# A change to a kernel

A Trainium2 kernel in raw Bass. Each change is traced through the code before it is run; then its result is given, and at the end why.

## The inputs

From the reference program:

~~~python
D_MODEL = 1024
BATCH = 1
SEQ = 512
DEPTH = 2
N_EVEN = (DEPTH + 1) // 2
N_ODD = DEPTH // 2
A_HEADS = 8
A_HEAD_DIM = 64
IDX_HEADS = 4
IDX_DIM = 64
TOPK_MAX = 256
Q_BLOCK = 128
B_HEADS = 4
B_DK = 64
B_DV = 128
GLA_RANK = 16
GLA_TAU = 16.0
GLA_CHUNK = 64
C_WIDTH = D_MODEL
CONV_WIDTH = 31
REL_BUCKETS = 32
REL_MAX_EXACT = 16
REL_MAX_DIST = 128
EPS = 1e-6
A_W = A_HEADS * A_HEAD_DIM
B_KW = B_HEADS * B_DK
B_VW = B_HEADS * B_DV
EVEN_SPLIT = [A_W, A_W, A_W, A_W,
              IDX_HEADS * IDX_DIM, IDX_DIM, IDX_HEADS,
              B_KW, B_KW, B_VW, B_VW, GLA_RANK]
EVEN_COLS = int(sum(EVEN_SPLIT))
ODD_SPLIT = [C_WIDTH, C_WIDTH, C_WIDTH]
ODD_COLS = int(sum(ODD_SPLIT))
MIX_W = A_W + B_VW
kernel_name = "hybrid_dsa_gla_conformer_block"
_drawn_inputs = setup_inputs
def setup_inputs(seed: int = 0) -> dict:
    key = jax.random.key(seed)
    ks = jax.random.split(key, 20)
    f32 = jnp.float32
    nrm = lambda k, shape, s: jax.random.normal(k, shape, f32) * s
    return {
        "x": nrm(ks[0], (BATCH, SEQ, D_MODEL), 1.0),
        "rel_bias": nrm(ks[1], (REL_BUCKETS, A_HEADS), 0.5),
        "norm_even": 1.0 + nrm(ks[2], (N_EVEN, D_MODEL), 0.02),
        "w_in_even": nrm(ks[3], (N_EVEN, D_MODEL, EVEN_COLS), D_MODEL ** -0.5),
        "w_gla_lr": nrm(ks[4], (N_EVEN, GLA_RANK, B_KW), GLA_RANK ** -0.5),
        "b_gla_lr": nrm(ks[5], (N_EVEN, B_KW), 0.1),
        "gla_norm": 1.0 + nrm(ks[6], (N_EVEN, B_DV), 0.02),
        "w_out_even": nrm(ks[7], (N_EVEN, MIX_W, D_MODEL), MIX_W ** -0.5),
        "norm_odd": 1.0 + nrm(ks[8], (N_ODD, D_MODEL), 0.02),
        "w_in_odd": nrm(ks[9], (N_ODD, D_MODEL, ODD_COLS), D_MODEL ** -0.5),
        "conv_w": nrm(ks[10], (N_ODD, CONV_WIDTH, C_WIDTH), CONV_WIDTH ** -0.5),
        "conv_b": nrm(ks[11], (N_ODD, C_WIDTH), 0.02),
        "conv_ln_g": 1.0 + nrm(ks[12], (N_ODD, C_WIDTH), 0.02),
        "conv_ln_b": nrm(ks[13], (N_ODD, C_WIDTH), 0.02),
        "w_out_odd": nrm(ks[14], (N_ODD, C_WIDTH, D_MODEL), C_WIDTH ** -0.5),
        "norm_f": 1.0 + nrm(ks[15], (D_MODEL,), 0.02),
    }
def setup_inputs(seed=0):
    import zlib
    import numpy as np
    out = dict(_drawn_inputs(seed))
    spreads = {}
    factors = {'norm_even': 2.949,
     'b_gla_lr': 2.97,
     'gla_norm': 6.568,
     'norm_odd': 6.336,
     'conv_b': 4.409,
     'conv_ln_g': 7.643,
     'conv_ln_b': 8.0,
     'norm_f': 2.864}
    for name, (base, spread) in spreads.items():
        noise = np.random.default_rng([zlib.crc32(name.encode()), seed]).standard_normal(out[name].shape)
        drawn = base * np.exp(spread * noise) if base else spread * noise
        out[name] = __import__('jax').numpy.asarray(drawn.astype(out[name].dtype))
    for name, factor in factors.items():
        out[name] = (out[name] * factor).astype(out[name].dtype)
    return out
~~~

## The kernel

This version passes the check below. Parts that the changes do not touch are left out, as marked.

~~~python
from contextlib import ExitStack
import concourse.bass as bass
from concourse import mybir
F32 = mybir.dt.float32
F32R = mybir.dt.float32r
BF16 = mybir.dt.bfloat16
I32 = mybir.dt.int32
U8 = mybir.dt.uint8
ALU = mybir.AluOpType
ACT = mybir.ActivationFunctionType
AX = mybir.AxisListType
P = 128
D = 1024
S = 512
KC = D // P
TB = S // P
EPS = 1e-6
AH, AD = 8, 64
IH, ID = 4, 64
BH, DK, DV = 4, 64, 128
RANK = 16
TAU = 16.0
TOPK = min(256, S // 4)
# ... lines 24 to 26 left out
NEG = -1.0e30
HIDDEN = -2.0e38
TAKEN = -3.0e38
C_QA, C_KA, C_VA, C_GA = 0, 512, 1024, 1536
C_QI = 2048
C_KI = C_QI + IH * ID
C_WI = C_KI + ID
C_QB = C_WI + IH
C_KB = C_QB + BH * DK
# ... lines 36 to 41 stand in the diff
    first = {}
    for d in range(S):
        if d < MAXEX:
            b = d
        else:
            b = min(NB - 1, MAXEX + int(math.log(d / MAXEX) / math.log(MAXD / MAXEX) * (NB - MAXEX) + 1e-6))
        first.setdefault(b, d)
    return [first[b] for b in range(NB)]
def plan_slots():
    a = lambda m, c: ("a", (0,), [(0, m, c, 256)])
# ... lines 52 to 58 stand in the diff
    s += b("e", C_VA, up) + b("e", C_GB, up) + b("e", C_GA, up)
    s += b("oe", 0, B_FIRST) + b("oe", 512, B_FIRST)
    vg = lambda c: ("a", (0,), [(0, "o", c * P, P), (P, "o", D + c * P, P)])
    gate = lambda n: a("o", 2 * D + n * 256)
# ... lines 63 to 65 left out
def hybrid_trunk(nc, x, rel_bias, norm_even, w_in_even, w_gla_lr, b_gla_lr, gla_norm, w_out_even,
# ... lines 67 to 69 left out
    WSRC = {"e": w_in_even[0], "oe": w_out_even[0], "o": w_in_odd[0], "oo": w_out_odd[0]}
    S_VB, S_QA, S_KA, S_VA, S_GB, S_GA, S_OE, S_ODD, S_OO = 4, 6, 8, 10, 12, 14, 16, 20, 32
    FIRST, evac_by = {}, []
    CHUNK, GATE = {}, {}
    for j, (kind, ks, pieces) in enumerate(SLOTS):
        if kind == "a":
            FIRST[j] = len(evac_by)
            if S_ODD <= j < S_OO:
                c0 = pieces[0][2]
                if c0 < D:
                    CHUNK[j] = c0 // P
                    evac_by += ["val", "act"]
                else:
# ... lines 83 to 89 stand in the diff
    def evacs_through(g, who):
        return sum(1 for e in evac_by[:g + 1] if e == who)
    raw_full, n_in = {}, [0, 0]
    for j, (_, ks, pieces) in enumerate(SLOTS):
# ... lines 94 to 96 left out
    with ctx:
        def sb(name, shape, dt=F32):
            return ctx.enter_context(nc.sbuf_tensor(name, shape, dt))
        def sem(name):
            return ctx.enter_context(nc.semaphore(name))
        w_raw = [sb(f"w_raw{i}", [P, 2048]) for i in range(2)]
        w_hi = [sb(f"w_hi{i}", [P, 2048], F32R) for i in range(3)]
        w_lo = [sb(f"w_lo{i}", [P, 2048], F32R) for i in range(3)]
        hT_hi = sb("hT_hi", [P, KC, S], F32R)
        hT_lo = sb("hT_lo", [P, KC, S], F32R)
        r_x = sb("r_x", [P, 4096])
        r_oa = sb("r_oa", [P, 2048])
        r_ob = sb("r_ob", [P, 2048])
        r_qa = sb("r_qa", [P, 2048])
        r_ka = sb("r_ka", [P, 2048])
        r_va = sb("r_va", [P, 2048])
        r_vb = sb("r_vb", [P, 2048])
        r_qkb = sb("r_qkb", [P, 2048])
        r_g = sb("r_g", [P, 4096])
        r_att = sb("r_att", [P, 2048])
        neg_mask = sb("neg_mask", [P, 1280], BF16)
        ident = sb("ident", [P, P])
        ident_bf = sb("ident_bf", [P, P], BF16)
        ones = sb("ones", [P, P])
        level_mask = sb("level_mask", [P, 6, P], U8)
        NROW = CW + 5
        pvec = sb("pvec", [P, KC, NROW])
# ... lines 124 to 131 stand in the diff
        ln_var = sb("ln_var", [P, TB])
        rstd = sb("rstd", [P, 16])
        minus_half = sb("minus_half", [P, 16])
        top8 = sb("top8", [P, 3, 8])
        row_max = sb("row_max", [P, TB * AH])
        neg_max = sb("neg_max", [P, TB * AH])
        row_sum = sb("row_sum", [P, TB * AH])
        row_inv = sb("row_inv", [P, TB * AH])
        chunk_decay = sb("chunk_decay", [P, 2, TB])
        state = sb("state", [P, TB, 2 * DV])
        x_t = r_x[:].rearrange("p (t d) -> p t d", t=TB)
        bias_tab = r_x[:].rearrange("p (h u) -> p h u", h=AH)
# ... lines 144 to 154 left out
        kiT = r_qa[:, 1024:1536]
        relu_b = [r_ka[:, 512 * i:512 * i + 512] for i in range(4)]
        score = {tb: r_va[:, o:o + P * (tb + 1)] for tb, o in ((1, 0), (2, 256), (3, 640))}
        MASK_AT = (0, 128, 384, 768)
# ... lines 159 to 170 left out
        bias_rev = r_vb[0:AH, 1024:1664]
# ... lines 172 to 192 left out
        bank = [ctx.enter_context(nc.psum_tensor(f"bank{i}", [P, 512], F32)) for i in range(8)]
        x_in = [sem(f"x_in{t}") for t in range(TB)]
        params_in = sem("params_in")
        rel_in = sem("rel_in")
        raw_in = [sem(f"raw_in{i}") for i in range(2)]
        table_in = sem("table_in")
# ... lines 199 to 203 left out
        hi_ready = sem("hi_ready")
        lo_ready = sem("lo_ready")
# ... lines 206 to 209 left out
        normed = sem("normed")
        params_T = sem("params_T")
        pvec_ready = sem("pvec_ready")
        rev_ready = sem("rev_ready")
        xor_ready = sem("xor_ready")
        hT_in_bank = sem("hT_in_bank")
        hT_hi_ready = sem("hT_hi_ready")
        hT_ready = sem("hT_ready")
        half_used = sem("half_used")
# ... lines 219 to 224 stand in the diff
        z_added = sem("z_added")
        softplus = sem("softplus")
        bsum_ready = sem("bsum_ready")
# ... lines 228 to 232 left out
        mask_ready = sem("mask_ready")
# ... lines 234 to 265 left out
        topk_step = sem("topk_step")
# ... lines 267 to 281 left out
        ITEM_NO = {it: n for n, it in enumerate(ITEMS)}
        FILLS = ["k0", "k1"] + [(lv, h) for lv in LEVELS for h in range(BH)] + [(0, h) for h in range(BH)]
        OB_FILLS = [f"ob{t}{par}" for t in range(TB) for par in range(2)]
        FILLS += ["kv0", "kv1", "kv2"] + OB_FILLS
        FILL_NO = {f: n for n, f in enumerate(FILLS)}
        FILL_AT = {}
        for s_, its in ITEM_STEP.items():
            for half, it in enumerate(its):
                FILL_AT[(s_, half if len(its) == 2 else 1)] = ["k0", "k1"] if it == "k" else [(it, h) for h in range(BH)]
        FILL_AT[(11, 0)] = [(0, h) for h in range(BH)] + ["kv0", "kv1", "kv2"]
        FILL_AT[(11, 1)] = OB_FILLS
        LAST_FILL = {"k": FILL_NO["k1"], **{lv: FILL_NO[(lv, BH - 1)] for lv in LEVELS}}
        NSTEP = TB * AH
# ... lines 295 to 301 stand in the diff
                eng.wait_ge(half_used, sum(1 for i in range(0, j + 1, 2) if SLOTS[i][0] == "b"))
        block = ctx.enter_context(nc.Block())
        @block.sync
        def _(sp):
            x_rows = x[0].rearrange("(t p) d -> t p d", p=P)
            sp.dma_start(x_t[:, 0, :], x_rows[0]).then_inc(x_in[0], 16)
            sp.dma_start(param_rows[0:CW, :], conv_w[0]).then_inc(params_in, 16)
            for r, v in ((ROW_NE, norm_even), (ROW_NO, norm_odd), (ROW_CB, conv_b), (ROW_LG, conv_ln_g),
                         (ROW_LB, conv_ln_b)):
# ... lines 311 to 317 stand in the diff
                kind, ks, pieces = SLOTS[j]
                if j >= 2:
                    sp.wait_ge(lo_ready, j - 1)
                for at, m, c0, n in pieces:
                    if kind == "a":
                        dst = w_raw[j % 2][:].rearrange("p (k n) -> p k n", k=KC)[:, :, at:at + n]
                        src = WSRC[m].rearrange("(k p) n -> p k n", p=P)[:, :, c0:c0 + n]
                    else:
                        dst = w_raw[j % 2][:].rearrange("p (k n) -> p k n", k=4)
                        src = WSRC[m].rearrange("(k p) n -> p k n", p=P)[:, ks[0]:ks[0] + 4, c0:c0 + n]
                    sp.dma_start(dst, src).then_inc(raw_in[j % 2], 16)
            load(0)
# ... lines 330 to 342 stand in the diff
                if j == S_ODD + 4:
                    sp.wait_ge(group_done, FIRST[S_ODD])
                    sp.dma_start(nf_row, norm_f.rearrange("(a n) -> a n", a=1).to_broadcast([P, D])).then_inc(nf_in, 16)
                load(j)
            out_rows = out[0].rearrange("(t p) d -> t p d", p=P)
            for t in range(TB):
                for half in range(2):
                    cols = slice(512 * half, 512 * half + 512)
                    sp.wait_ge(y_ready, 2 * t + half + 1)
                    sp.dma_start(out_rows[t][:, cols], x_t[:, t, cols]).then_inc(out_done, 16)
            sp.wait_ge(out_done, 16 * 2 * TB)
        @block.gpsimd
        def _(pool):
# ... lines 356 to 360 left out
            def affine(dst, src, op, fill, step, mult):
                return nc.gpsimd.affine_select(out=dst, in_=src, compare_op=op, fill=fill, base=0,
                                               pattern=[[step, P]], channel_multiplier=mult)
            link(nc.gpsimd.memset(ident[:], 0.0))
            link(affine(ident[:], ident[:], ALU.not_equal, 1.0, -1, 1))
# ... lines 366 to 370 left out
            link(nc.gpsimd.memset(neg_mask[:, 0:P], 0.0))
            affine(neg_mask[:, 0:P], neg_mask[:, 0:P], ALU.is_ge, NEG, -1, 1).then_inc(pool_const, 1)
# ... lines 373 to 377 left out
                                        ALU.pow).then_inc(done, 1)
            def split_lo(j):
                pool.wait_ge(hi_ready, j + 1)
# ... lines 381 to 396 stand in the diff
            nc.gpsimd.memset(r_att[:], 0.0).then_inc(att_zero, 1)
            def diff(it):
                n = ITEM_NO[it]
# ... lines 400 to 426 left out
            for s_ in range(NS):
                if s_ + 2 < NS:
                    split_lo(s_ + 2)
                if s_ == 2:
                    for n, tb in enumerate((1, 2, 3)):
                        pool.wait_ge(score_step, IH * (n + 1))
                        diag = score[tb][:, P * tb:P * tb + P]
                        affine(diag, diag, ALU.is_ge, HIDDEN, -1, 1).then_inc(causal_ready, 1)
# ... lines 435 to 446 left out
                if s_ == S_OO - 1:
# ... lines 448 to 452 left out
                    for c in range(KC):
                        pool.wait_ge(hT_hi_ready, 3 * KC + c + 1)
                        nc.gpsimd.tensor_tensor(hT_lo[:, c, :], m_f32[c % 4], hT_hi[:, c, :].bitcast(F32),
# ... lines 456 to 459 left out
        def _(act):
# ... lines 461 to 464 left out
                act.wait_ge(act_chain, chain[0])
            def split_hi(j):
                act.wait_ge(raw_in[j % 2], raw_full[j])
# ... lines 468 to 474 stand in the diff
            def hT_high(rnd, order, bank_of, scale):
                for n, c in enumerate(order):
                    act.wait_ge(hT_in_bank, KC * rnd + n + 1)
                    nc.scalar.activation(hT_hi[:, c, :], bank[bank_of(n)][:], ACT.Copy,
                                         scale=scale(c)).then_inc(hT_hi_ready, 1)
            def empty(g, dst, rows=P, scale=1.0, func=ACT.Copy):
                act.wait_ge(group_done, g + 1)
                nc.scalar.activation(dst, bank[g % 4][0:rows, :], func, scale=scale).then_inc(act_emptied, 1)
# ... lines 483 to 489 left out
            hT_high(0, range(KC), lambda n: n, lambda c: pvec[:, c, ROW_NE:ROW_NE + 1])
# ... lines 491 to 495 left out
            def soft(n):
# ... lines 497 to 499 left out
                w = P * (n // AH + 1)
                nc.scalar.activation(prob[n % 2][:, 0:w], logit[n % 2][:, 0:w], ACT.Exp, bias=neg_max[:, n:n + 1],
                                     accum_out=row_sum[:, n:n + 1]).then_inc(prob_ready, 1)
            for s_ in range(S_OE):
                if s_ + 2 < NS:
                    split_hi(s_ + 2)
                g = FIRST[s_]
                if s_ == 0:
# ... lines 508 to 515 stand in the diff
                    nc.scalar.activation(wi[:], bank[6][:, 0:TB * (RANK + IH)].rearrange(
                        "p (t c) -> p t c", t=TB)[:, :, RANK:], ACT.Copy,
                        scale=ID ** -0.5 * IH ** -0.5).then_inc(wi_ready, 1)
                    n = 0
                    for tb in (1, 2, 3):
                        for h in range(IH):
# ... lines 522 to 525 left out
                            nc.scalar.activation(relu_b[n % 4][:, 0:w], bank[4 + n % 2][:, 0:w],
                                                 ACT.Relu).then_inc(relu_ready, 1)
                            n += 1
                    empty(g + 1, qbT[:, S:], scale=DK ** -0.5)
# ... lines 530 to 533 left out
                elif s_ == 3:
                    empty(g, kbT[:, 0:S])
                    empty(g + 1, kbT[:, S:])
                    act.wait_ge(bsum_ready, 1)
                    nc.scalar.activation(q_dec, bsum, ACT.Exp, scale=1.0 / TAU).then_inc(exp_ready, 1)
                elif s_ == S_VB + 1:
                    act.wait_ge(table_in, 16 * AH)
# ... lines 541 to 544 left out
                elif S_QA <= s_ < S_VA:
                    its = ITEM_STEP.get(s_ + 1, [])
                    c = 2 * (s_ - S_QA) if s_ < S_KA else 2 * (s_ - S_KA)
                    if s_ == S_KA:
                        act.wait_ge(score_step, 3 * IH)
# ... lines 550 to 557 left out
                elif s_ == S_VA + 1:
                    act.wait_ge(mask_ready, 3)
                    for t in range(TB):
                        empty(g + t, va[:, t, :])
# ... lines 562 to 567 left out
                elif s_ >= ATT_S0:
                    for u in range(TB):
                        n0 = AH * (s_ - ATT_S0) + 2 * u
# ... lines 571 to 574 left out
                        if s_ == S_GB + 1:
                            if u == 0:
                                act.wait_ge(fill_done, len(FILLS))
                            empty(g + u, gate_b[:, u, :])
                        if s_ == S_GA + 1 and u < TB - 1:
                            empty(g + u, gate_a[:, u, :])
                    if s_ == S_GB + 1:
                        act.wait_ge(act_emptied, evacs_through(FIRST[S_GB] + 3, "act"))
                        nc.scalar.activation(r_vb[:], r_vb[:], ACT.Silu).then_inc(gates_silu, 1)
            act.wait_ge(act_emptied, evacs_through(FIRST[S_GA] + 2, "act"))
            nc.scalar.activation(gate_a[:, 0:TB - 1, :], gate_a[:, 0:TB - 1, :], ACT.Silu).then_inc(gates_silu, 1)
            empty(FIRST[S_GA] + TB - 1, gate_a[:, TB - 1, :], func=ACT.Silu)
            wait_slot_used(act, S_OE - 1)
            hT_high(1, B_FIRST, lambda n: n, lambda c: 1.0 if c < 4 else pb3[:, 2:3])
            def row_squares(base, n0):
                for half in range(2):
                    for t in range(TB):
                        act.wait_ge(dve_emptied, base + TB * half + t + 1)
                        n = TB * half + t
                        if n0 + n:
                            act.wait_ge(half_squares, n0 + n)
                        nc.scalar.activation(sq_junk[:, 0:512], x_t[:, t, 512 * half:512 * half + 512], ACT.Square,
                                             accum_out=half_sq[:, n:n + 1]).then_inc(half_squares, 1)
            for s_ in range(S_OE, S_ODD):
# ... lines 599 to 601 left out
            hT_high(2, range(KC), lambda n: 4 + n % 4, lambda c: pvec[:, c, ROW_NO:ROW_NO + 1])
            def products(c):
                act.wait_ge(u_ready, c + 1)
                for k in range(POOL_TAPS):
                    tap = PE_TAPS + k
                    src = upad[c % 3][:, tap:tap + S]
                    if k == 0:
                        if c >= 3:
                            act.wait_ge(conv_done, c - 2)
                        nc.scalar.activation(pool_acc[c % 3], src, ACT.Identity, scale=pvec[:, c, tap:tap + 1],
# ... lines 612 to 624 left out
            for s_ in range(S_ODD, S_OO):
                split_hi(s_ + 2)
                g = FIRST[s_]
                if s_ in CHUNK:
# ... lines 629 to 636 left out
                    act.wait_ge(group_done, g + 2)
                    nc.scalar.activation(sgl[c % 2], bank[(g + 1) % 4][:], ACT.Sigmoid).then_inc(act_emptied, 1)
# ... lines 639 to 647 left out
            act.wait_ge(act_emptied, evacs_through(FIRST[S_OO] - 1, "act"))
            nc.scalar.activation(r_qa[:], r_qa[:], ACT.Silu).then_inc(gates_silu, 1)
            nc.scalar.activation(r_ka[:], r_ka[:], ACT.Silu).then_inc(gates_silu, 1)
            for c in range(KC):
# ... lines 652 to 654 left out
                if c >= 1:
                    act.wait_ge(m_ready, c)
                    nc.scalar.activation(hT_hi[:, c - 1, :], m_f32[(c - 1) % 4], ACT.Copy).then_inc(hT_hi_ready, 1)
            act.wait_ge(m_ready, KC)
            nc.scalar.activation(hT_hi[:, KC - 1, :], m_f32[(KC - 1) % 4], ACT.Copy).then_inc(hT_hi_ready, 1)
# ... lines 660 to 663 left out
        def _(dve):
# ... lines 665 to 669 left out
            def scale_rows(t, count):
                dve.wait_ge(rstd_ready, count)
                nc.vector.tensor_scalar(oa[:, t, :], x_t[:, t, 0:512], rstd[:, t:t + 1], None, ALU.mult)
                nc.vector.tensor_scalar(ob[:, t, :], x_t[:, t, 512:], rstd[:, t:t + 1], None,
                                        ALU.mult).then_inc(normed, 1)
            def row_variance(t, n0):
# ... lines 676 to 678 left out
                nc.vector.scalar_tensor_tensor(out=stat[:, t:t + 1], in0=half_sq[:, TB + t:TB + t + 1], scalar=1.0 / D,
                                               in1=stat[:, t:t + 1], op0=ALU.mult, op1=ALU.add).then_inc(var_ready, 1)
            def hT_low(rnd, order, bank_of, scale):
                for n, c in enumerate(order):
                    dve.wait_ge(hT_hi_ready, KC * rnd + n + 1)
                    nc.vector.scalar_tensor_tensor(
                        out=hT_lo[:, c, :], in0=bank[bank_of(n)][:], scalar=scale(c),
                        in1=hT_hi[:, c, :].bitcast(F32), op0=ALU.mult, op1=ALU.subtract).then_inc(hT_ready, 1)
# ... lines 687 to 689 left out
            nc.vector.tensor_copy(pb3[:, 0:3], bank[1][:, 0:3]).then_inc(pvec_ready, 1)
# ... lines 691 to 706 left out
            nc.vector.memset(bias_rev[:, S:S + P], 0.0).then_inc(rev_ready, 1)
# ... lines 708 to 713 left out
            nc.vector.tensor_copy(level_mask[:, 5, :], ident[:]).then_inc(masks_ready, 1)
            for i in range(2):
                dve.wait_ge(z_done, i + 1)
                nc.vector.tensor_scalar(lin[0][:, S * i:S * i + S], bank[7][:], pb3[:, i:i + 1], None,
# ... lines 718 to 720 left out
            for tb in (1, 2, 3):
                w = P * (tb + 1)
                for h in range(IH):
                    dve.wait_ge(relu_ready, n + 1)
                    if h == 0:
                        ins = nc.vector.tensor_scalar(score[tb], relu_b[n % 4][:, 0:w], wi[:, tb, 0:1], None, ALU.mult)
                    else:
                        dve.wait_ge(score_step, n)
                        ins = nc.vector.scalar_tensor_tensor(out=score[tb], in0=relu_b[n % 4][:, 0:w],
                                                             scalar=wi[:, tb, h:h + 1], in1=score[tb],
                                                             op0=ALU.mult, op1=ALU.add)
# ... lines 732 to 735 left out
                                                op1=ALU.subtract))
            for b in range(8):
                ins = nc.vector.tensor_tensor_scan(bsum[:, P * b:P * b + P], ones[:], lin[2][:, P * b:P * b + P],
# ... lines 739 to 746 stand in the diff
                            dve.wait_ge(topk_step, n - 2)
                        if step == 0:
                            ins = nc.vector.max(top8[:, tb - 1, :], score[tb])
                        else:
# ... lines 751 to 761 stand in the diff
            def operand(it):
                n = ITEM_NO[it]
                dve.wait_ge(exp_ready, n + 2)
                v = lin[n % 4]
                if it == "k":
                    nc.vector.tensor_tensor(v, v, kbT, ALU.mult).then_inc(operand_ready, 1)
                    return
                vv, kv, qv = (a.rearrange("p (b c) -> p b c", c=2 * it) for a in (v, kbT, qbT))
                nc.vector.tensor_tensor(vv[:, :, 0:it], vv[:, :, 0:it], kv[:, :, 0:it], ALU.mult)
                nc.vector.tensor_tensor(vv[:, :, it:], vv[:, :, it:], qv[:, :, it:],
                                        ALU.mult).then_inc(operand_ready, 1)
            def empty_fill(f):
                n = FILL_NO[f]
                b = bank[4 + n % 4]
# ... lines 776 to 798 left out
                if f[:2] == "kv":
# ... lines 800 to 803 left out
                    for i in range(2):
                        ins = nc.vector.scalar_tensor_tensor(
                            out=state[:, t + 1, DV * i:DV * i + DV], in0=state[:, t, DV * i:DV * i + DV],
                            scalar=chunk_decay[:, i, t:t + 1], in1=b[:, DV * i:DV * i + DV], op0=ALU.mult, op1=ALU.add)
# ... lines 808 to 810 left out
                nc.vector.tensor_copy(ob[:, t, :].rearrange("p (i r e) -> p i r e", i=2, r=2)[:, :, par, :],
                                      b[:, 0:2 * DV].rearrange("p (i e) -> p i e", i=2)).then_inc(fill_emptied, 1)
            operand("k")
# ... lines 814 to 825 stand in the diff
                dve.wait_ge(ob_squared, t + 1)
                nc.vector.tensor_reduce(stat[:, 4 * t:4 * t + 4], sq_b[t % 2].rearrange("p (h e) -> p h e", h=BH),
                                        AX.X, ALU.add).then_inc(ob_summed, 1)
            def logits(n):
                tb, h = divmod(n, AH)
# ... lines 831 to 834 left out
                nc.vector.tensor_tensor_reduce(out=logit[n % 2][:, 0:w], in0=bank[4 + n % 2][:, 0:w],
                                               in1=bias_tab[:, h, S - w:S], scale=1.0, scalar=-3.0e38, op0=ALU.add,
                                               op1=ALU.max, accum_out=row_max[:, n:n + 1]).then_inc(logit_ready, 1)
                dve.wait_ge(logit_ready, n + 1)
                nc.vector.tensor_scalar(neg_max[:, n:n + 1], row_max[:, n:n + 1], -1.0, None,
                                        ALU.mult).then_inc(max_ready, 1)
            def empty_oa(tb):
                dve.wait_ge(pv_done, AH * (tb + 1))
                link(nc.vector.reciprocal(row_inv[:, AH * tb:AH * tb + AH], row_sum[:, AH * tb:AH * tb + AH]))
                inv = row_inv[:, AH * tb:AH * tb + AH].unsqueeze(2).to_broadcast([P, AH, AD])
                nc.vector.tensor_tensor(oa[:, tb, :].rearrange("p (h d) -> p h d", h=AH),
                                        bank[7][:].rearrange("p (h d) -> p h d", h=AH), inv,
                                        ALU.mult).then_inc(oa_emptied, 1)
            dve.wait_ge(table_in, 16 * AH)
            logits(0)
            for n in range(NSTEP):
                if n + 1 < NSTEP:
                    logits(n + 1)
                w = P * (n // AH + 1)
# ... lines 854 to 856 left out
                nc.vector.tensor_copy(probT[n % 2][:, 0:w], bank[6][:, 0:w]).then_inc(probT_ready, 1)
                if n % AH == 0 and n:
                    empty_oa(n // AH - 1)
                if n == 2:
                    dve.wait_ge(ob_summed, TB)
                    nc.vector.tensor_scalar(stat[:], stat[:], 1.0 / DV, EPS, ALU.mult, ALU.add).then_inc(ob_var, 1)
                if n == 20:
                    dve.wait_ge(gates_silu, 1)
                    nc.vector.tensor_tensor(r_ob[:], r_ob[:], r_vb[:], ALU.mult).then_inc(mixed_b, 1)
                if n == 6:
                    dve.wait_ge(ob_rstd, 1)
                    g16 = r_ob[:].rearrange("p (g e) -> p g e", e=DV)
                    link(nc.vector.tensor_tensor(g16, g16, rstd[:].unsqueeze(2).to_broadcast([P, 16, DV]), ALU.mult))
            dve.wait_ge(gates_silu, 2)
            dve.wait_ge(oa_emptied, TB - 1)
            nc.vector.tensor_tensor(oa[:, 0:TB - 1, :], oa[:, 0:TB - 1, :], gate_a[:, 0:TB - 1, :],
                                    ALU.mult).then_inc(mixed_a, 1)
            empty_oa(TB - 1)
            dve.wait_ge(oa_emptied, TB)
            dve.wait_ge(act_emptied, evacs_through(FIRST[S_GA] + TB - 1, "act"))
            nc.vector.tensor_tensor(oa[:, TB - 1, :], oa[:, TB - 1, :], gate_a[:, TB - 1, :],
                                    ALU.mult).then_inc(mixed_a, 1)
            hT_low(1, B_FIRST, lambda n: n, lambda c: 1.0 if c < 4 else pb3[:, 2:3])
            def residual(s0, variance, scaled_rows):
                for half in range(2):
                    for t in range(TB):
                        g = FIRST[s0 + 2 * half] + t
# ... lines 884 to 894 stand in the diff
            for i in range(3):
                ins = nc.vector.memset(upad[i][:, 0:CW - 1], 0.0)
            link(ins)
            chunk_slots = sorted(CHUNK, key=lambda j: CHUNK[j])
            def glu(c):
                g = FIRST[chunk_slots[c]]
                dve.wait_ge(act_emptied, evacs_through(g + 1, "act"))
                nc.vector.tensor_tensor(upad[c % 3][:, CW - 1:PADW], bank[g % 4][:], sgl[c % 2],
                                        ALU.mult).then_inc(u_ready, 1)
            FIRST_TAP = PE_TAPS + POOL_TAPS
            taps = list(range(FIRST_TAP, CW))
# ... lines 906 to 908 left out
            def tap(c, i):
                acc = bank[4 + c % 3][:]
# ... lines 911 to 915 left out
                nc.vector.scalar_tensor_tensor(
                    out=acc if i < len(taps) - 1 else conv_y(c), in0=upad[c % 3][:, k:k + S],
                    scalar=pvec[:, c, k:k + 1], in1=acc, op0=ALU.mult,
# ... lines 919 to 932 left out
            for c in range(KC):
                nc.vector.scalar_tensor_tensor(out=conv_y(c), in0=bank[7][:], scalar=-1.0 / D, in1=conv_y(c),
                                               op0=ALU.mult, op1=ALU.add).then_inc(centred, 1)
            dve.wait_ge(lnvar_done, 1)
            nc.vector.tensor_scalar(ln_var[:], bank[4][:, 0:TB], 1.0 / D, EPS, ALU.mult, ALU.add).then_inc(lnvar_ready, 1)
# ... lines 938 to 944 left out
            for c in range(KC + 1):
                if c < KC:
                    nc.vector.tensor_tensor(conv_y(c), conv_y(c), bank[5][:], ALU.mult).then_inc(scaled, 1)
                if c >= 1:
# ... lines 949 to 951 left out
                    nc.vector.tensor_tensor(m_f32[(c - 1) % 4], conv_y(c - 1), gate_s(c - 1), ALU.mult).then_inc(m_ready, 1)
            dve.wait_ge(nf_in, 16)
            def final_rows(t):
                dve.wait_ge(rstd_ready, 2 * TB + t + 1)
                for half in range(2):
                    cols = slice(512 * half, 512 * half + 512)
                    nc.vector.scalar_tensor_tensor(out=x_t[:, t, cols], in0=x_t[:, t, cols], scalar=rstd[:, t:t + 1],
                                                   in1=nf_row[:, cols], op0=ALU.mult, op1=ALU.mult).then_inc(y_ready, 1)
            residual(S_OO, lambda t: row_variance(t, 2 * TB), final_rows)
        @block.tensor
        def _(pe):
            pe.wait_ge(pool_chain, 2)
            pe.wait_ge(params_in, 16 * 9)
# ... lines 965 to 968 left out
            nc.tensor.transpose(bank[1][:, 0:3], small_rows[:], ident[0:3, 0:3]).then_inc(params_T, 1)
            def transpose_rows(rnd, order, ready, bank_of, reuse):
                for first in (0, 4):
                    for t in range(TB):
                        for n in range(first, first + 4):
                            ready(n, t)
                            if t == 0 and n >= 4 and reuse:
                                pe.wait_ge(hT_ready, KC * rnd + n - 3)
                            ins = nc.tensor.transpose(bank[bank_of(n)][:, P * t:P * t + P], hx(t, order[n]), ident[:])
                            if t == TB - 1:
                                ins.then_inc(hT_in_bank, 1)
            pe.wait_ge(pvec_ready, 2)
            transpose_rows(0, range(KC), lambda n, t: pe.wait_ge(normed, t + 1), lambda n: n, False)
            def bank_free(g):
# ... lines 983 to 985 left out
                if evac_by[g - 4] == "act":
                    pe.wait_ge(act_emptied, evacs_through(g - 4, "act"))
                elif evac_by[g - 4] == "val":
                    pe.wait_ge(u_ready, evacs_through(g - 4, "val"))
                else:
# ... lines 991 to 1008 stand in the diff
                ks = SLOTS[j][1]
                first, final = j % 2 == 0, j % 2 == 1
                if first and part[0] == 0:
                    bank_free(g)
                wh = w_hi[j % 3][:].rearrange("p (k n) -> p k n", k=4)
                wl = w_lo[j % 3][:].rearrange("p (k n) -> p k n", k=4)
                for i in range(*part):
                    k = ks[i]
                    if hT_round is not None:
                        pe.wait_ge(hT_ready, KC * hT_round + (i if first else 4 + i) + 1)
                    for q, (h, w) in enumerate(((hT_hi, wh), (hT_hi, wl), (hT_lo, wh))):
                        ins = nc.tensor.matmul(bank[g % 4][:], h[:, k, P * t:P * t + P], w[:, i, :],
                                               start=(first and i == 0 and q == 0), stop=(final and i == 3 and q == 2))
                if part[1] == 4:
                    if final:
# ... lines 1024 to 1044 stand in the diff
                    if n >= 2:
                        pe.wait_ge(relu_ready, n - 1)
                    p0 = 64 * (h % 2)
                    nc.tensor.matmul(bank[4 + n % 2][:, 0:P * (tb + 1)], qiT[p0:p0 + 64, h // 2, P * tb:P * tb + P],
                                     kiT[p0:p0 + 64, 0:P * (tb + 1)], start=True, stop=True).then_inc(idx_done, 1)
# ... lines 1050 to 1056 stand in the diff
                n = FILL_NO[f]
                b = bank[4 + n % 4]
                if n >= 4:
                    pe.wait_ge(fill_emptied, n - 3)
                if f in ("k0", "k1"):
# ... lines 1062 to 1066 left out
                    for a, t in enumerate((0, 1) if f == "k0" else (2,)):
                        for i in range(2):
                            ins = nc.tensor.transpose(b[:, 256 * a + P * i:256 * a + P * i + P],
                                                      lin[0][:, S * i + P * t:S * i + P * t + P], ident[:])
                    ins.then_inc(fill_done, 1)
                    return
                if isinstance(f, tuple):
# ... lines 1074 to 1076 left out
                    p0, at = 64 * (h % 2), S * (h // 2)
# ... lines 1078 to 1095 left out
                pe.wait_ge(fill_emptied, FILL_NO[(0, BH - 1)] + 1)
# ... lines 1097 to 1109 left out
            def qk(n):
                tb, h = divmod(n, AH)
                w, p0 = P * (tb + 1), 64 * (h % 2)
                if n == 0:
                    pe.wait_ge(fill_emptied, len(FILLS))
                    pe.wait_ge(act_emptied, evacs_through(FIRST[S_VA] - 1, "act"))
# ... lines 1116 to 1120 left out
                if tb and h == 0:
                    pe.wait_ge(mask_ready, tb)
# ... lines 1123 to 1132 left out
            def pv(n):
                tb, h = divmod(n, AH)
                pe.wait_ge(probT_ready, n + 1)
                if n == 0:
                    pe.wait_ge(act_emptied, evacs_through(FIRST[S_VA] + 3, "act"))
# ... lines 1138 to 1143 left out
            for s_ in range(3, S_OE):
                slot_ready(s_)
                if SLOTS[s_][0] == "a":
                    for half in range(2):
                        group_a(s_, half)
                        fills(s_, half)
                elif s_ < ATT_S0:
                    for half in range(2):
                        unit_b(s_, 2 * half)
                        unit_b(s_, 2 * half + 1)
                        fills(s_, half)
                    if s_ == ATT_S0 - 1:
                        qk(0)
                else:
                    for t in range(TB):
                        for half in range(2):
                            n = AH * (s_ - ATT_S0) + 2 * t + half
                            if n + 1 < NSTEP:
                                qk(n + 1)
                            unit_b(s_, t, part=(2 * half, 2 * half + 2))
# ... lines 1164 to 1167 left out
            pe.wait_ge(act_emptied, evacs_through(FIRST[S_OE] - 1, "act"))
            pe.wait_ge(mixed_b, 1)
            def rows_mixed(n, t):
                if n >= 4:
                    pe.wait_ge(mixed_a, 1 if t < TB - 1 else 2)
                if n == 7:
                    pe.wait_ge(oa_emptied, TB)
            transpose_rows(1, B_FIRST, rows_mixed, lambda n: n, False)
            for s_ in range(S_OE, S_ODD):
                slot_ready(s_)
                for t in range(TB):
                    unit_b(s_, t, hT_round=1 if s_ < S_OE + 2 and t == 0 else None)
            transpose_rows(2, range(KC), lambda n, t: pe.wait_ge(normed, TB + t + 1), lambda n: 4 + n % 4, True)
            def pe_taps(c):
# ... lines 1182 to 1185 left out
                for k in range(PE_TAPS):
                    ins = nc.tensor.matmul(bank[4 + c % 3][:], tap_diag[c % 2][k], upad[c % 3][:, k:k + S],
                                           start=(k == 0), stop=(k == PE_TAPS - 1))
                ins.then_inc(taps_done, 1)
            def ln_sum(c):
                pe.wait_ge(conv_done, c + 1)
                ins = nc.tensor.matmul(bank[7][:], ones[:], conv_y(c), start=(c == 0), stop=(c == KC - 1))
                if c == KC - 1:
                    ins.then_inc(mean_done, 1)
            for s_ in range(S_ODD, S_OO):
                slot_ready(s_)
                group_a(s_, 0, hT_round=2 if s_ == S_ODD else None)
# ... lines 1198 to 1239 left out
~~~

## The check

Each version is built for the chip and then run in the instruction-level simulator with its race detector on. The run must end, and the outputs must be finite and agree with the reference within bounds. A version can fail by a data race, a semaphore race, a deadlock, NaN or inf, wrong values, a read of memory that it has not written, or a refusal by the build. The simulator fills memory that was never written with NaN and refuses most reads of bytes that still belong to an earlier tile. The race detector takes semaphore waits and drains, with what follows from them, as order. Queue order serves between TensorE's matmuls and transposes, except in the row-tile case below; on another engine it does not order a compute instruction's write after an earlier compute instruction's read, whatever the distance. It also counts as data races, when nothing orders them, two engines on one PSUM bank and 32-partition quadrant, reads included; two matmuls from different row tiles of one tiling mode into one bank and quadrant; and two Pool instructions in which different Q7 cores both read or both write the same 16 partitions, the cores being counted from each operand's start partition. A wait on an engine's compute instruction covers its earlier compute instructions. Most reads of SBUF or PSUM bytes last written under another tensor's name are refused, padding included.

## Change 1, to the kernel above

~~~diff
--- before.py
+++ after.py
@@ -36,6 +36,7 @@
 C_VB = C_KB + BH * DK
 C_GB = C_VB + BH * DV
 C_LR = C_GB + BH * DV
+M_KI = ID + RANK + IH
 B_FIRST = (4, 5, 6, 7, 0, 1, 2, 3)
 def bucket_starts():
     import math
@@ -52,7 +53,7 @@
     b = lambda m, c, ks: [("b", ks[0:4], [(0, m, c, 512)]), ("b", ks[4:8], [(0, m, c, 512)])]
     up = tuple(range(KC))
     s = [a("e", C_QI),
-         ("a", (0,), [(0, "e", C_KI, ID), (ID, "e", C_KI, ID), (128, "e", C_LR, RANK), (144, "e", C_WI, IH)]),
+         ("a", (0,), [(0, "e", C_KI, ID), (ID, "e", C_LR, RANK), (ID + RANK, "e", C_WI, IH)]),
          a("e", C_QB), a("e", C_KB)]
     s += b("e", C_VB, up)
     s += [a("e", C_QA), a("e", C_QA + 256), a("e", C_KA), a("e", C_KA + 256)]
@@ -83,7 +84,7 @@
                     GATE[j] = (c0 - 2 * D) // P
                     evac_by += ["act", "act"]
             else:
-                evac_by += ["act", "act"]
+                evac_by += ["act"] if j == 1 else ["act", "act"]
         elif j % 2 == 0:
             FIRST[j] = FIRST[j + 1] = len(evac_by)
             evac_by += ["residual" if j >= S_OE else "act"] * TB
@@ -124,8 +125,8 @@
         pb3 = sb("pb3", [P, 4])
         small_rows = sb("small_rows", [3, P])
         rel_rows = sb("rel_rows", [AH, NB])
-        w_lr = sb("w_lr", [RANK, BH * DK])
-        lwT = sb("lwT", [RANK + IH, S])
+        w_lr = sb("w_lr", [ID + RANK, BH * DK])
+        lwT = sb("lwT", [M_KI, S])
         wi = sb("wi", [P, TB, IH])
         stat = sb("stat", [P, 16])
         half_sq = sb("half_sq", [P, 2 * TB])
@@ -219,6 +220,8 @@
         group_done = sem("group_done")
         act_emptied = sem("act_emptied")
         dve_emptied = sem("dve_emptied")
+        ki_ready = sem("ki_ready")
+        ki_twice = sem("ki_twice")
         wi_T = sem("wi_T")
         wi_ready = sem("wi_ready")
         z_done = sem("z_done")
@@ -295,7 +298,7 @@
         ATT_S0 = S_GB
         def wait_slot_used(eng, j):
             if SLOTS[j][0] == "a":
-                eng.wait_ge(group_done, FIRST[j] + 2)
+                eng.wait_ge(group_done, FIRST[j] + (1 if j == 1 else 2))
             elif j % 2:
                 eng.wait_ge(group_done, FIRST[j] + TB)
             else:
@@ -311,7 +314,7 @@
                 sp.dma_start(param_rows[r:r + 1, :], v).then_inc(params_in, 16)
             sp.dma_start(small_rows[0:2, :], b_gla_lr[0].rearrange("(a n) -> a n", a=2)).then_inc(params_in, 16)
             sp.dma_start(small_rows[2:3, :], gla_norm).then_inc(params_in, 16)
-            sp.dma_start(w_lr[:], w_gla_lr[0]).then_inc(params_in, 16)
+            sp.dma_start(w_lr[ID:ID + RANK, :], w_gla_lr[0]).then_inc(params_in, 16)
             for t in range(1, TB):
                 sp.dma_start(x_t[:, t, :], x_rows[t]).then_inc(x_in[t], 16)
             def load(j):
@@ -330,13 +333,17 @@
             sp.dma_start(rel_rows[:], rel_bias.rearrange("b h -> h b"),
                          allow_slow_non_contiguous=True).then_inc(rel_in, 16)
             load(1)
-            sp.wait_ge(rev_ready, 1)
-            sp.wait_ge(normed, TB)
-            for h in range(AH):
-                row = bias_rev[h:h + 1, 127:127 + S]
-                src = bass.AP(row.tensor, row.offset, [list(row.ap[0]), [-1, P], [1, S]])
-                sp.dma_start(bias_tab[:, h, :], src).then_inc(table_in, 16)
             for j in range(2, NS):
+                if j == 3:
+                    sp.wait_ge(rev_ready, 1)
+                    sp.wait_ge(normed, TB)
+                    for h in range(AH):
+                        row = bias_rev[h:h + 1, 127:127 + S]
+                        src = bass.AP(row.tensor, row.offset, [list(row.ap[0]), [-1, P], [1, S]])
+                        sp.dma_start(bias_tab[:, h, :], src).then_inc(table_in, 16)
+                if j == 4:
+                    sp.wait_ge(ki_ready, 1)
+                    sp.dma_start(kiT[ID:2 * ID, :], kiT[0:ID, :]).then_inc(ki_twice, 16)
                 if j == S_OE + 2:
                     sp.wait_ge(logit_ready, NSTEP)
                     sp.dma_start(x_t, x[0].rearrange("(t p) d -> p t d", p=P)).then_inc(x_again, 16)
@@ -381,16 +388,16 @@
                 if j >= 3:
                     wait_slot_used(pool, j - 3)
                 if j == 1:
-                    v = lambda t: t[:].rearrange("p (k n) -> p k n", k=KC)[:, :, 0:148]
+                    v = lambda t: t[:].rearrange("p (k n) -> p k n", k=KC)[:, :, 0:M_KI]
                 else:
                     v = lambda t: t[:]
                 nc.gpsimd.tensor_tensor(v(w_lo[j % 3]), v(w_raw[j % 2]), v(w_hi[j % 3]).bitcast(F32),
                                         ALU.subtract).then_inc(lo_ready, 1)
             for t in range(TB):
                 rsqrt(t, t + 1, var_ready, t + 1, rstd_ready)
+            split_lo(0)
             pool.wait_ge(xor_ready, 1)
             affine(ixor_up, ixor, ALU.is_gt, 0.0, 1, -1).then_inc(pool_const, 1)
-            split_lo(0)
             split_lo(1)
             pool.wait_ge(params_T, 2)
             pool.wait_ge(squares, TB)
@@ -468,7 +475,7 @@
                 if j >= 3:
                     wait_slot_used(act, j - 3)
                 if j == 1:
-                    v = lambda t: t[:].rearrange("p (k n) -> p k n", k=KC)[:, :, 0:148]
+                    v = lambda t: t[:].rearrange("p (k n) -> p k n", k=KC)[:, :, 0:M_KI]
                 else:
                     v = lambda t: t[:]
                 nc.scalar.activation(v(w_hi[j % 3]), v(w_raw[j % 2]), ACT.Copy).then_inc(hi_ready, 1)
@@ -508,8 +515,9 @@
                     empty(g, qiT[:, 0, :])
                     empty(g + 1, qiT[:, 1, :])
                 elif s_ == 1:
-                    empty(g, kiT)
-                    empty(g + 1, lwT[:], rows=RANK + IH)
+                    act.wait_ge(group_done, g + 1)
+                    nc.scalar.activation(kiT[0:ID, :], bank[g % 4][0:ID, :], ACT.Copy).then_inc(ki_ready, 1)
+                    nc.scalar.activation(lwT[ID:M_KI, :], bank[g % 4][ID:M_KI, :], ACT.Copy).then_inc(act_emptied, 1)
                 elif s_ == 2:
                     empty(g, qbT[:, 0:S], scale=DK ** -0.5)
                     act.wait_ge(wi_T, 1)
@@ -739,8 +747,8 @@
                                                    0.0, ALU.mult, ALU.add)
             ins.then_inc(bsum_ready, 1)
             dve.wait_ge(causal_ready, 3)
-            n = 0
-            for r in range(TOPK // 8):
+            def topk_round(r):
+                n = 6 * r
                 for step in range(2):
                     for tb in (1, 2, 3):
                         if n >= 3:
@@ -751,11 +759,16 @@
                             ins = nc.vector.match_replace(score[tb], top8[:, tb - 1, :], score[tb], TAKEN)
                         ins.then_inc(topk_step, 1)
                         n += 1
-            dve.wait_ge(topk_step, n)
-            for tb in (1, 2, 3):
-                w = P * (tb + 1)
-                nc.vector.tensor_scalar(neg_mask[:, MASK_AT[tb]:MASK_AT[tb] + w], score[tb],
-                                        0.5 * (HIDDEN + TAKEN), NEG, ALU.is_gt, ALU.mult).then_inc(mask_ready, 1)
+            def topk_masks():
+                dve.wait_ge(topk_step, 6 * ROUNDS)
+                for tb in (1, 2, 3):
+                    w = P * (tb + 1)
+                    nc.vector.tensor_scalar(neg_mask[:, MASK_AT[tb]:MASK_AT[tb] + w], score[tb],
+                                            0.5 * (HIDDEN + TAKEN), NEG, ALU.is_gt, ALU.mult).then_inc(mask_ready, 1)
+            ROUNDS = TOPK // 8
+            EARLY_ROUNDS = ROUNDS - 8
+            for r in range(EARLY_ROUNDS):
+                topk_round(r)
             dve.wait_ge(exp_ready, 1)
             link(nc.vector.tensor_copy(chunk_decay[:], q_dec.rearrange("p (i t c) -> p i t c", i=2, c=P)[:, :, :, P - 1]))
             nc.vector.tensor_tensor(q_dec, q_dec, qbT, ALU.mult).then_inc(operand_ready, 1)
@@ -814,12 +827,19 @@
             operand(64)
             for f in ("k0", "k1"):
                 empty_fill(f)
+            late = EARLY_ROUNDS
             for s_ in range(7, 11):
                 for it in ITEM_STEP[s_]:
                     for h in range(BH):
                         empty_fill((it, h))
+                    if late < ROUNDS:
+                        topk_round(late)
+                        late += 1
                 for it in ITEM_STEP.get(s_ + 1, []):
                     operand(it)
+            for r in range(late, ROUNDS):
+                topk_round(r)
+            topk_masks()
             for f in FILLS[FILL_NO[(0, 0)]:]:
                 empty_fill(f)
             for t in range(TB):
@@ -884,11 +904,9 @@
                         dve.wait_ge(group_done, g + 1)
                         xs = x_t[:, t, 512 * half:512 * half + 512]
                         nc.vector.tensor_tensor(xs, bank[g % 4][:], xs, ALU.add).then_inc(dve_emptied, 1)
-                        if half and t:
-                            variance(t - 1)
-                            scaled_rows(t - 1)
-                variance(TB - 1)
-                scaled_rows(TB - 1)
+                        if half:
+                            variance(t)
+                            scaled_rows(t)
             dve.wait_ge(x_again, 16)
             residual(S_OE, lambda t: row_variance(t, 0), lambda t: scale_rows(t, TB + t + 1))
             hT_low(2, range(KC), lambda n: 4 + n % 4, lambda c: pvec[:, c, ROW_NO:ROW_NO + 1])
@@ -991,18 +1009,27 @@
                     pe.wait_ge(dve_emptied, evacs_through(g - 4, "residual"))
             def slot_ready(j):
                 pe.wait_ge(lo_ready, j + 1)
-            def group_a(j, i, hT_round=None):
+            def group_a(j, i, hT_round=None, between=None):
                 g = FIRST[j] + i
                 bank_free(g)
-                m = 128 if j != 1 or i == 0 else RANK + IH
+                m = M_KI if j == 1 else P
                 wh = w_hi[j % 3][:].rearrange("p (k n) -> p k n", k=KC)
                 wl = w_lo[j % 3][:].rearrange("p (k n) -> p k n", k=KC)
-                for k in range(KC):
-                    if hT_round is not None:
+                passes = ((wh, hT_hi), (wh, hT_lo), (wl, hT_hi))
+                if j == 0 and i == 0:
+                    order = [(k, q) for k in range(KC) for q in (0, 1)] + [(k, 2) for k in range(KC)]
+                else:
+                    order = [(k, q) for k in range(KC) for q in range(3)]
+                for n, (k, q) in enumerate(order):
+                    if hT_round is not None and q == 0:
                         pe.wait_ge(hT_ready, KC * hT_round + k + 1)
-                    for q, (w, h) in enumerate(((wh, hT_hi), (wh, hT_lo), (wl, hT_hi))):
-                        ins = nc.tensor.matmul(bank[g % 4][0:m, :], w[:, k, P * i:P * i + m], h[:, k, :],
-                                               start=(k == 0 and q == 0), stop=(k == KC - 1 and q == 2))
+                    if j == 0 and i == 0 and (k, q) == (0, 2):
+                        pe.wait_ge(lo_ready, 1)
+                    if between is not None and n == 3 * KC // 2:
+                        between()
+                    w, h = passes[q]
+                    ins = nc.tensor.matmul(bank[g % 4][0:m, :], w[:, k, P * i:P * i + m], h[:, k, :],
+                                           start=(n == 0), stop=(n == 3 * KC - 1))
                 ins.then_inc(group_done, 1)
             def unit_b(j, t, part=(0, 4), hT_round=None):
                 g = FIRST[j] + t
@@ -1024,21 +1051,22 @@
                         ins.then_inc(group_done, 1)
                     elif t == TB - 1:
                         ins.then_inc(half_used, 1)
-            slot_ready(0)
+            pe.wait_ge(hi_ready, 1)
             group_a(0, 0, hT_round=0)
             group_a(0, 1)
             slot_ready(1)
             group_a(1, 0)
-            group_a(1, 1)
             slot_ready(2)
             group_a(2, 0)
-            pe.wait_ge(act_emptied, 4)
+            pe.wait_ge(act_emptied, 3)
             pe.wait_ge(hT_ready, KC)
             for t in range(TB):
-                ins = nc.tensor.transpose(bank[6][:, (RANK + IH) * t:(RANK + IH) * (t + 1)], lwT[:, P * t:P * t + P],
-                                          ident[0:RANK + IH, 0:RANK + IH])
+                ins = nc.tensor.transpose(bank[6][:, (RANK + IH) * t:(RANK + IH) * (t + 1)],
+                                          lwT[ID:M_KI, P * t:P * t + P], ident[ID:M_KI, ID:M_KI])
             ins.then_inc(wi_T, 1)
-            nc.tensor.matmul(bank[7][:], w_lr[:, 0:P], lwT[0:RANK, :], start=True, stop=True).then_inc(z_done, 1)
+            nc.tensor.matmul(bank[7][:], w_lr[ID:ID + RANK, 0:P], lwT[ID:ID + RANK, :], start=True,
+                             stop=True).then_inc(z_done, 1)
+            pe.wait_ge(ki_twice, 16)
             n = 0
             for tb in (1, 2, 3):
                 for h in range(IH):
@@ -1050,7 +1078,7 @@
                     n += 1
                 if tb == 1:
                     pe.wait_ge(z_added, 1)
-                    nc.tensor.matmul(bank[7][:], w_lr[:, P:2 * P], lwT[0:RANK, :], start=True,
+                    nc.tensor.matmul(bank[7][:], w_lr[ID:ID + RANK, P:2 * P], lwT[ID:ID + RANK, :], start=True,
                                      stop=True).then_inc(z_done, 1)
             group_a(2, 1)
             def fill(f):
~~~

### Trace

1. The diff, in order.
- `M_KI = 84`. Slot 1 holds KI at columns 0..63, LR at 64..79 and WI at 80..83, in three DMAs.
- `evac_by` gets one entry for j == 1, so every later group number, and its bank `g % 4`, moves by one.
- `w_lr` has 80 rows and `lwT` 84, with data from partition 64 up. New semaphores are `ki_ready` and `ki_twice`. `wait_slot_used` counts one group for slot 1.
- SP: the `bias_tab` DMAs move to j == 3, and the `kiT` copy is at j == 4.
- Pool: width 84 for slot 1, and `split_lo(0)` before the `xor_ready` wait. ACT: width 84, and two reads of the one slot-1 bank.
- DVE: top-k rounds split into early and late, masks later, and `residual` calls variance and scaling inside the loop.
- PE: reordered passes in `group_a(0,0)`, `group_a(1,1)` gone, transposes and z matmuls from partition 64, and a `ki_twice` wait.

2. Slot 1 data. The pieces fill columns 0..83 of each 256-column block, and both splits touch `0:M_KI`. The matmul takes `w[:, k, 0:84]` into `bank[2][0:84]`. ACT reads partitions 0..63 and 64..83, both legal starts. `lwT[64:84]` is written before `act_emptied` reaches 3 (two from slot 0, one here). PE waits for 3, then reads exactly those rows. `w_lr[64:80]` is written by its DMA, and `ident[64:84, 64:84]` is a true identity block. These bytes all have a writer.

3. Does the copy of `kiT` close? ACT writes rows 0..63 and increments `ki_ready`. SP waits for 1 and copies them to rows 64..127, and PE does `pe.wait_ge(ki_twice, 16)` before the index matmuls. A cycle? `ki_ready` needs group 2, hence `lo_ready` 2, and ACT passes `split_hi(3)` first, which needs load(3). Load(3) is issued before the copy and waits only for `lo_ready` 2, `rev_ready` and `normed`. No cycle is seen.

4. Row tiles. The index matmuls alternate `p0` 0 and 64 with banks 4 and 5. Four heads per block keep parity aligned, so each bank sees one row tile. The z matmuls in bank 7 and the transposes in bank 6 all start at row 64. No mixing arises.

5. `group_a(0,0)`: order is 16 matmuls of (k,0),(k,1), then 8 of (k,2). `hi_ready` 1 covers `w_hi[0]`, `hT_ready` k+1 covers both hT parts, and `lo_ready` 1 is awaited at (0,2), the first use of `wl`. Start at n = 0 and stop at n = 23 are right. The Pool move puts the `xor_ready` wait and the `ixor_up` select behind `split_lo(0)`, which waits for `hi_ready` 1, which comes from ACT's first split. That call's position lies in left-out lines, but nothing printed ties it to `ixor_up`.

6. Top-k. TOPK = 128, so ROUNDS = 16 and 8 are early. Round 8 starts at n = 48 and waits for `topk_step` 46. The loop and the remainder loop finish round 15 at 96, which is what `topk_masks` waits for. ACT reaches `mask_ready` 3 only at s_ = 11, and the DVE masks need no fills past step 10, so no cycle. `va` is overwritten after that wait.

7. `residual`: for half 1, `dve_emptied` for row t is raised before `variance(t)`. ACT's square waits on that, then Pool's rsqrt, then the scaling. None of these waits needs a DVE instruction that comes after it, so this costs time only.

8. Group numbering. Slots 0..3 now give 2+1+2+2 = 7 groups. Slots 4/5 add 4 (11), the four QA/KA slots 8 (19), and VA, GB and GA 12 (31). So `FIRST[S_OE]` = 31, where it was 32. In the attention part, `bank_free` follows g-4, which shifts consistently. Group 4 reuses bank 0 after `act_emptied` 1. That closes ordinary reuse, but not places where a fixed bank number meets `g % 4`.

9. Those places are the hT rounds. Round 0 fills banks n = 0..7. Group 0 writes bank 0 after `hT_ready` 1, and later groups follow a wait of 8, so it is safe. Round 2 uses `4 + n % 4`, disjoint from groups 0..3. Round 1 uses `lambda n: n`, so transposed chunk n = 3 (c = 7) sits in bank 3.

10. What holds the first output-projection matmul off bank 3? `unit_b(S_OE, 0, hT_round=1)` has g = 31 and bank 31 % 4 = 3. `bank_free(31)` selects `evac_by[27]` = "act", a wait already implied by `evacs_through(FIRST[S_OE] - 1, "act")`. Then i = 0 waits `hT_ready` 8 + 0 + 1 = 9, which says only that chunk n = 0, in bank 0, has been read. Its matmul with start=True then writes bank 3. With g = 32 the bank was 0, exactly the one that 9 covers.

11. Might DVE have read bank 3 already? `hT_low(1, ...)` is issued after the last `mixed_a` multiply, and its n = 3 instruction reads `bank[3]` and raises `hT_ready` to 12. PE needs `mixed_a` 2 for its last transposes, but that does not cover n = 1..3 of `hT_low`. After 9, DVE still has n = 1, 2 and 3 to run while PE may write bank 3. The 12 wait comes at i = 3, after nine matmuls into that bank. ACT's read for n = 3 is likewise covered only by `hT_ready` 12. Lines 983 to 985 of `bank_free` are left out, and only an extra guard there could order this; the old numbering needed none. The Trainium skill's PSUM page says TensorE writing a bank and quadrant while VectorE reads it is a collision; here even the bytes coincide, so chunk 7 of `hT_lo` could be damaged too.

12. Remaining uses: group 32 (t = 1) writes bank 0 after the 12 wait, so it is safe. For S_ODD, `FIRST` = 39, and the conv banks 4..7 stay disjoint from `g % 4`. GLU and ACT both index with `g % 4` and `(g + 1) % 4`.

13. Weighing: steps 2 to 7 close on printed waits. Step 10 leaves PE's first S_OE matmul and DVE's `hT_low` n = 3 read on bank 3 with no order. The forecast is a data race in PSUM at the start of the even output projection, with wrong values only as its consequence.

Verdict before the run: it fails with a data race (chance of passing: 6 in 100).

### Result

The version failed with a data race.

~~~text
PsumBankConflict: PSUM bank conflict (core 0): PE WRITE(bank3) and the earlier Activation READ(bank3) both use PSUM bank 3, partitions 0-31, and nothing orders them: the earlier instruction is Activation instruction #129 and engine PE is only synchronized with Activation instructions through #126.
Prior Instruction I-854 : ACT Activation wait:S[hT_in_bank]>=12 out=[dt.float32r@hT_hi_set+3584:[[4096, 128], [1, 512]]] in=[dt.float32@bank3_set:[[512, 128], [1, 512]], 0, dt.float32@pb3_set+2:[[4, 128], [1, 1]], 0] func=ActivationFunctionType.Copy  update:S[hT_hi_ready]++1
Current Instruction I-4119 :  PE Matmult wait:S[hT_ready]>=9 out=[dt.float32@bank3_set:[[512, 128], [1, 512]]] in=[dt.float32r@w_hi1_set:[[2048, 128], [1, 512]], dt.float32r@hT_hi_set+2048:[[4096, 128], [1, 128]]] start_tensor_calc=True stop_tensor_calc=False tile_size=(128, 128) tile_position=(0, 0) 
~~~

## Trying a fix

Steps 9 to 11 found this fault. The message's PE write after `hT_ready` 9 is group 31's first matmul into bank 3; the Activation read after `hT_in_bank` 12 is round 1's n = 3. A repair must give chunk n the bank of group `FIRST[S_OE] + n` for n below 4; that restores the old pairing without a further wait.

~~~diff
--- before.py
+++ after.py
@@ -297,4 +297,5 @@
         NSTEP = TB * AH
         ATT_S0 = S_GB
+        mixed_bank = lambda n: (FIRST[S_OE] + n) % 4 if n < 4 else n
         def wait_slot_used(eng, j):
             if SLOTS[j][0] == "a":
@@ -594,5 +595,5 @@
             empty(FIRST[S_GA] + TB - 1, gate_a[:, TB - 1, :], func=ACT.Silu)
             wait_slot_used(act, S_OE - 1)
-            hT_high(1, B_FIRST, lambda n: n, lambda c: 1.0 if c < 4 else pb3[:, 2:3])
+            hT_high(1, B_FIRST, mixed_bank, lambda c: 1.0 if c < 4 else pb3[:, 2:3])
             def row_squares(base, n0):
                 for half in range(2):
@@ -897,5 +898,5 @@
             nc.vector.tensor_tensor(oa[:, TB - 1, :], oa[:, TB - 1, :], gate_a[:, TB - 1, :],
                                     ALU.mult).then_inc(mixed_a, 1)
-            hT_low(1, B_FIRST, lambda n: n, lambda c: 1.0 if c < 4 else pb3[:, 2:3])
+            hT_low(1, B_FIRST, mixed_bank, lambda c: 1.0 if c < 4 else pb3[:, 2:3])
             def residual(s0, variance, scaled_rows):
                 for half in range(2):
@@ -1201,5 +1202,5 @@
                 if n == 7:
                     pe.wait_ge(oa_emptied, TB)
-            transpose_rows(1, B_FIRST, rows_mixed, lambda n: n, False)
+            transpose_rows(1, B_FIRST, rows_mixed, mixed_bank, False)
             for s_ in range(S_OE, S_ODD):
                 slot_ready(s_)
~~~

Chunks n = 0..3 move to banks 3, 0, 1, 2. Group 31 writes bank 3 after `hT_ready` 9, which covers both reads of n = 0; groups 32 to 34 follow the wait for 12. Banks 0..3 are all emptied before the transposes, and banks 4..7 keep their guards. No count changes. The remaining risk is a later fault, likely in left-out lines of the odd layer whose groups also moved by one. Chance of passing: 85 in 100.

The patched version passed the check.

The run confirms that rotating the banks removes the conflict and that nothing it hid fails in the simulator; the patched version was not run on a chip. The patch cures the fault: the first matmul of group 31 now writes the bank of chunk n = 0, whose two reads `hT_ready` 9 covers. It adds no wait and takes back no part of the change. Its edits to `hT_high`, `hT_low` and `transpose_rows` were run only together. The "must" before the patch is too strict: by the printed waits, a `hT_ready` wait for 12 before group 31's first matmul would also order both reads of bank 3. That repair was not run.

## Why change 1 failed

The deciding rule is in the check: two engines on one PSUM bank and quadrant need order between them, reads included. The Trainium skill's PSUM page makes overlapping accesses a collision on the chip, and a matmul with `start=True` landing before either read would also destroy chunk 7. Before the change, the first output group wrote bank 0, whose two readers the first `hT_ready` wait already covered.

The trace in hindsight. The forecast was right. Steps 10 and 11 decided it, and both hold. Step 11 led with DVE's `hT_low` read and named ACT's "likewise"; the message reports the ACT read, and both are unordered. Step 5 rested on left-out lines for the place of ACT's first split, so step 13 overstated it in saying that steps 2 to 7 close on printed waits. Step 11 rested on the unseen part of `bank_free`; the result settles the latter, since PE is synchronized with ACT only through #126. The patched version keeps the `kiT` copy, the reordered passes and the split top-k, so those closed doubts hold in the simulator.

To carry over. When a change adds a group to a rotation such as `g % 4` or removes one, recompute the bank of every later group that meets a fixed bank number, and check that its first write is ordered after the earlier reads and writes of that bank by every other engine in the same quadrants.
